# Transformer layer with gated sparse and latent attention and gated MLP

A Trainium2 kernel in Tile, and a series of changes to it. Each change is traced through the code, then its result is given.

The kernel runs 512 tokens of width 1024 through three pool scopes: `p1` builds the modulated input and the first projections, `p2` runs eight heads of each of two kinds of attention, and `p3` does the second norm and the feed-forward part. Most large matrix products take each fp32 operand as an F32R part plus a remainder, made by `split`, and add three matmuls in PSUM through `mm3`; the eight banks are shared out by the tags in `BANKS`. Most weights stream through `load_w`, whose raw, high and low tiles rotate over 5, 4 and 4 slots. The two `compress` generators are stepped inside the `gemm256` calls of `kv_group(0, ...)`, so their matmuls interleave with the key and value projections. No semaphore is written by hand: the framework orders instructions by their recorded accesses to each tile, and a slot passes on only when every accessor of its tile has finished.

## The inputs

The reference program's inputs, by name, type and shape:

~~~text
x: float32 [1, 512, 1024]
c: float32 [1, 1024]
w_ada: float32 [1, 1024, 6144]
b_ada: float32 [1, 6144]
attn_norm: float32 [1, 1024]
ffn_norm: float32 [1, 1024]
w_in: float32 [1, 1024, 5336]
nsa_q_norm: float32 [1, 128]
nsa_kc_norm: float32 [1, 128]
nsa_ks_norm: float32 [1, 128]
nsa_kw_norm: float32 [1, 128]
cmp_k_pe: float32 [1, 32, 128]
cmp_k_w1: float32 [1, 4096, 256]
cmp_k_w2: float32 [1, 256, 128]
cmp_v_pe: float32 [1, 32, 128]
cmp_v_w1: float32 [1, 4096, 256]
cmp_v_w2: float32 [1, 256, 128]
mla_cq_norm: float32 [1, 384]
mla_ckv_norm: float32 [1, 256]
w_uq: float32 [1, 384, 1536]
w_ukv: float32 [1, 256, 2048]
mla_q_norm: float32 [1, 192]
mla_k_norm: float32 [1, 192]
w_o: float32 [1, 1024, 1024]
w_up: float32 [1, 1024, 5632]
w_conv: float32 [1, 3, 5632]
b_conv: float32 [1, 5632]
w_down: float32 [1, 2816, 1024]
~~~

## The kernel

This version passes the check below. Parts that the changes do not touch are left out, as marked.

~~~python
from contextlib import ExitStack
import numpy as np
import concourse.bass as bass
import concourse.tile as tile
from concourse import mybir
from concourse._compat import with_exitstack
from concourse.masks import make_identity
F32 = mybir.dt.float32
F32R = mybir.dt.float32r
BF16 = mybir.dt.bfloat16
AF = mybir.ActivationFunctionType
ALU = mybir.AluOpType
AX = mybir.AxisListType
P = 128
S = 512
D = 1024
NT = S // P
KD = D // P
HD = 128
EPS = 1e-6
NEG = -1e30
DFF = 2816
NF = DFF // P
O_Q, O_KC, O_VC, O_KS, O_VS, O_KW, O_VW = 0, 1024, 1280, 1536, 1792, 2048, 2304
O_NG, O_CQ, O_CKV, O_KR, O_BG = 2560, 2584, 2968, 3224, 3288
QK = 192
TABW = 1793
RD = 64
LL = (0, 1, 1, 1, 2, 2, 2, 3, 3, 4, 5, 6, 7, 8, 8, 8, 8)
XS = ((0, 0, 1, 1), (1, 1, 1, 1))
@with_exitstack
def tile_hybrid_layer(
    ctx: ExitStack,
    tc: tile.TileContext,
    x, w_ada, b_ada, w_in, cmp_k_w1, cmp_v_w1, w_uq, w_ukv, w_o, w_up, w_down,
    vec_a, vec_b, vec_c, row_cq, row_ckv, row_g, cmp_w2, tab, rope_c, rope_s,
    out,
    dbg=None,
):
    nc = tc.nc
    vec, act, pool, pe = nc.vector, nc.scalar, nc.gpsimd, nc.tensor
    dma = nc.sync.dma_start
    dma2 = nc.gpsimd.dma_start
    const = ctx.enter_context(tc.tile_pool(name="const", bufs=1))
    big = ctx.enter_context(tc.tile_pool(name="big", bufs=1))
    wp = ctx.enter_context(tc.tile_pool(name="wp", bufs=1))
    pj = ctx.enter_context(tc.tile_pool(name="pj", bufs=1))
    sm = ctx.enter_context(tc.tile_pool(name="sm", bufs=4))
    ps = ctx.enter_context(tc.tile_pool(name="ps", bufs=2, space=bass.MemoryType.PSUM))
    def dump(name, ap):
        if dbg is not None and name in dbg:
            dma2(dbg[name], ap)
    BANKS = {"S": 2, "T": 2, "O": 1, "G": 2, "F": 1}
    def bank(tag):
        return ps.tile([P, 512], F32, name="ps" + tag, tag=tag, bufs=BANKS[tag])
    BIG = {"hT": 16, "U": 8, "KV": 8, "cq": 10, "q": 4, "ml": 12}
    def slot(tag, name, dtype=F32):
        return big.tile([P, 512], dtype, name=name, tag=tag, bufs=BIG[tag])
    def f(ap):
        return ap.bitcast(F32)
    def split(hi, lo, src):
        act.activation(hi, src, AF.Copy)
        vec.tensor_sub(lo, src, f(hi))
    def mm(o, lhsT, rhs, start, stop):
        pe.matmul(o, lhsT, rhs, start=start, stop=stop, skip_group_check=True)
    def mm3(o, ah, al, bh, bl, start, stop):
        mm(o, ah, bh, start, False)
        mm(o, ah, bl, False, False)
        mm(o, al, bh, False, stop)
    def raw_unit():
        return wp.tile([P, 512], F32, name="wr", tag="wr", bufs=5)
    def load_w(segs, k0, kk, raw=None):
        n = sum(g[2] for g in segs)
        assert kk * n <= 512
        raw = raw_unit() if raw is None else raw
        wh = wp.tile([P, 512], F32R, name="wh", tag="wh", bufs=4)
        wl = wp.tile([P, 512], F32R, name="wl", tag="wl", bufs=4)
        rv, hv, lv = (a[:, :kk * n].rearrange("p (k n) -> p k n", k=kk) for a in (raw, wh, wl))
        at = 0
        for src, c0, m in segs:
            dma(rv[:, :, at:at + m],
                src[k0 * P:(k0 + kk) * P, c0:c0 + m].rearrange("(k p) n -> p k n", p=P))
            at += m
        split(wh[:, :kk * n], wl[:, :kk * n], raw[:, :kk * n])
        return hv, lv
    def gemv_step(acc, w, k, init, side=False):
        if side and k == 0 and init:
            act.activation(acc, w, AF.Copy, scale=csil[:, 0:1])
        elif side:
            act.activation(w, w, AF.Copy, scale=csil[:, k:k + 1])
            pool.tensor_tensor(acc, acc, w, op=ALU.add)
        elif k == 0 and init:
            vec.tensor_scalar(acc, w, csil[:, 0:1], None, op0=ALU.mult)
        else:
            vec.scalar_tensor_tensor(acc, w, csil[:, k:k + 1], acc, op0=ALU.mult, op1=ALU.add)
    def gemv(acc, c0, init, ks=range(KD)):
        for k in ks:
            w = raw_unit()
            dma(w, w_ada[k * P:(k + 1) * P, c0:c0 + 512])
            gemv_step(acc, w, k, init, c0 < 5 * D)
    def rstd(o, ss, n, shape):
        ms = sm.tile(list(shape), F32, name="ms", tag="ms")
        vec.tensor_scalar(ms, ss, 1.0 / n, EPS, op0=ALU.mult, op1=ALU.add)
        nh = neghalf[:shape[0]]
        nh = nh.to_broadcast(list(shape)) if len(shape) == 2 else nh.unsqueeze(2).to_broadcast(list(shape))
        pool.tensor_tensor(o, ms, nh, op=ALU.pow)
    ident = const.tile([P, P], F32, name="ident")
    make_identity(nc, ident)
    identb = const.tile([P, P], BF16, name="identb")
    vec.tensor_copy(identb, ident)
    neghalf = const.tile([P, 1], F32, name="neghalf")
    vec.memset(neghalf, -0.5)
    ones = const.tile([P, P], F32, name="ones")
    vec.memset(ones, 1.0)
    fold = const.tile([P, 64], F32, name="fold")
    vec.tensor_add(fold, ident[:, 0:64], ident[:, 64:128])
    for g in range(2):
        vec.tensor_scalar(fold[:, g * 32:g * 32 + 31], fold[:, g * 32:g * 32 + 31], fold[:, g * 32 + 31:g * 32 + 32], None,
                          op0=ALU.add)
    colA = const.tile([P, 64], F32, name="colA")
    colB = const.tile([P, 76], F32, name="colB")
    gcol = const.tile([P, 1], F32, name="gcol")
    qcol = const.tile([P, 1], F32, name="qcol")
    csil = const.tile([P, KD], F32, name="csil")
    cw = const.tile([P, 4, 2 * NF], F32, name="cw")
    pe_t = colB[:, 12:76]
    mA = const.tile([P, KD], F32, name="mA")
    mS = const.tile([P, KD], F32, name="mS")
    fA = const.tile([P, KD], F32, name="fA")
    fS = const.tile([P, KD], F32, name="fS")
    maskb = const.tile([P, P], BF16, name="maskb")
    tabs = const.tile([P, TABW], F32, name="tabs")
    CT, ST = tabs[:, 0:512], tabs[:, 512:1024]
# ... lines 134 to 137 left out
    rowg = const.tile([P, 384], F32, name="rowg")
    g_mk, g_mq = rowg[:, 0:RD], rowg[:, RD:2 * RD]
    g_k = rowg[:, P:3 * P].rearrange("p (a d) -> p a d", a=2)
    gates = const.tile([P, 24, NT], F32, name="gates")
    krr = const.tile([P, NT, RD], F32, name="krr")
    krp = const.tile([P, NT, 2, RD], F32, name="krp")
    pool.memset(krp, 0.0)
    sskr = const.tile([P, NT], F32, name="sskr")
    kch = const.tile([P, 64], F32R, name="kch")
    kcl = const.tile([P, 64], F32R, name="kcl")
    vch = const.tile([32, 2, HD], F32R, name="vch")
    vcl = const.tile([32, 2, HD], F32R, name="vcl")
    hTh, hTl = [], []
    cqT, ckvT = [], []
    def gemm256(segs, post, tag="G", side=None, per=0):
        lh, ll = hTh, hTl
        bs = [bank(tag), bank(tag)]
        for u in range(4):
            wh, wl = load_w(segs, 2 * u, 2)
            for kk in range(2):
                k = 2 * u + kk
                for t in range(NT):
                    ts = slice(t * P, (t + 1) * P)
                    mm3(bs[t // 2][:, (t % 2) * 256:(t % 2 + 1) * 256], lh[k][:, ts], ll[k][:, ts],
                        wh[:, kk, :], wl[:, kk, :], t % 2 == 0 and k == 0, k == KD - 1)
            for _ in range(per):
                next(side, None)
        for th in range(2):
            post(th, bs[th])
    def rope_2x2(b, th, gain, m, name, C_t, S_t):
        qg = pj.tile([P, 512], F32, name=name, tag="qg")
        vec.tensor_mul(qg.rearrange("p (t e) -> p t e", t=m), b.rearrange("p (t e) -> p t e", t=m), gain)
        a1 = pj.tile([P, 512], F32, name="a1", tag="t1")
        a2 = pj.tile([P, 512], F32, name="a2", tag="t2")
        Cv = C_t[:, 2 * th:2 * th + 2, :].unsqueeze(2).to_broadcast([P, 2, 2, HD])
        vec.tensor_tensor(a1.rearrange("p (t h d) -> p t h d", t=2, h=2),
                          qg.rearrange("p (t h d) -> p t h d", t=2, h=2), Cv, op=ALU.mult)
        sv = S_t[:, 2 * th:2 * th + 2, :]
        vec.tensor_tensor(
            a2.rearrange("p (t h x d) -> p t h x d", t=2, h=2, x=2),
            bass.AP(tensor=qg.tensor, offset=qg.offset + 64,
                    ap=[qg.ap[0], [256, 2], [128, 2], [-64, 2], [1, 64]]),
            bass.AP(tensor=sv.tensor, offset=sv.offset, ap=[sv.ap[0], [HD, 2], [0, 2], [64, 2], [1, 64]]),
            op=ALU.mult)
        vec.tensor_add(a1, a1, a2)
        return a1
    def sumsq(b, dst):
        n = b.shape[-1]
        sq = pj.tile([P, QK], F32, name="sq", tag="sqs")
        act.activation(sq[:, 0:n], b, AF.Square, accum_out=dst)
    KV = {}
    def kv_group(g, s1=None, s2=None, tag="G"):
        Kt = {}
        for br in range(2):
            Kt[br] = (slot("KV", f"Kh{br}", F32R), slot("KV", f"Kl{br}", F32R))
        tabl = []
        def post_k(th, b):
            if not tabl:
                for src in (rope_c, rope_s):
                    tt_ = raw_unit().rearrange("p (t d) -> p t d", t=NT)
                    dma(tt_, src)
                    tabl.append(tt_)
            s4 = sm.tile([P, 4], F32, name="s4")
            for i in range(4):
                sumsq(b[:, i * HD:(i + 1) * HD], s4[:, i:i + 1])
            r4 = sm.tile([P, 4], F32, name="r4")
            rstd(r4, s4, HD, [P, 4])
            gk = g_k.rearrange("p a d -> p (a d)")[:, None, :].to_broadcast([P, 2, 256])
            a = rope_2x2(b, th, gk, 2, "kg", tabl[0], tabl[1])
            kn = pj.tile([P, 512], F32, name="kn", tag="qg")
            vec.tensor_mul(kn.rearrange("p (a d) -> p a d", a=4), a.rearrange("p (a d) -> p a d", a=4),
                           r4.unsqueeze(2).to_broadcast([P, 4, HD]))
            tr = bank("F")
            for br in range(2):
                for tt in range(2):
                    pe.transpose(tr[:, (br * 2 + tt) * P:(br * 2 + tt + 1) * P],
                                 kn[:, (tt * 2 + br) * P:(tt * 2 + br + 1) * P], ident)
            for br in range(2):
                cs = slice(th * 256, (th + 1) * 256)
                split(Kt[br][0][:, cs], Kt[br][1][:, cs], tr[:, br * 256:(br + 1) * 256])
        gemm256([(w_in, O_KS + g * P, P), (w_in, O_KW + g * P, P)], post_k, tag, s1, 4 if s1 else 0)
        V = []
        def post_v(th, b):
            vh, vl = slot("KV", f"Vh{th}", F32R), slot("KV", f"Vl{th}", F32R)
            split(vh, vl, b)
            V.append((vh, vl))
        gemm256([(w_in, O_VS + g * P, P), (w_in, O_VW + g * P, P)], post_v, "G", s2, 4 if s2 else 0)
        KV[g] = (Kt, V)
    NQ = {}
    def q_head(h):
        b = bank("G")
        for u in range(2):
            wh, wl = load_w([(w_in, O_Q + h * P, P)], 4 * u, 4)
            for kk in range(4):
                k = 4 * u + kk
                mm3(b, wh[:, kk, :], wl[:, kk, :], hTh[k], hTl[k], k == 0, k == KD - 1)
        qg = pj.tile([P, 512], F32, name="qgT", tag="qg")
        act.activation(qg, b, AF.Copy, scale=qcol)
        sq = pj.tile([P, 512], F32, name="sqT", tag="t1")
        act.activation(sq, b, AF.Square)
        sb = bank("F")
        for t in range(NT):
            mm(sb[:, t:t + 1], sq[:, t * P:(t + 1) * P], ones[:, 0:1], True, True)
        rq = sm.tile([P, NT], F32, name="rq", tag="rq")
        rstd(rq, sb[:, 0:NT], HD, [P, NT])
        a2 = pj.tile([P, 512], F32, name="a2", tag="t2")
        vec.tensor_mul(a2[0:64, :], qg[64:128, :], ST[64:128, :])
        vec.tensor_mul(a2[64:128, :], qg[0:64, :], ST[0:64, :])
        a1 = pj.tile([P, 512], F32, name="a1", tag="t1")
        vec.tensor_mul(a1, qg, CT)
        vec.tensor_add(a1, a1, a2)
        qh, ql = slot("q", "qh", F32R), slot("q", "ql", F32R)
        split(qh, ql, a1)
        NQ[h] = (qh, ql, rq)
    MQ = {}
    def mla_q_pair(p):
# ... lines 254 to 256 left out
        ss = sm.tile([P, 2, NT], F32, name="ssm", tag="ssm")
        rq = sm.tile([P, 2, NT], F32, name="rm", tag="rm")
        sl = [load_w([(w_uq, p * 384, 384)], k, 1) for k in range(3)]
        for th in range(2):
            qn = pj.tile([P, 2, 2, HD], F32, name="qn", tag="qn")
            qr = pj.tile([P, 2, 2, RD], F32, name="qr", tag="qr")
# ... lines 263 to 275 left out
            a1 = pj.tile([P, 512], F32, name="a1", tag="t1")
            a2 = pj.tile([P, 512], F32, name="a2", tag="t2")
# ... lines 278 to 302 left out
    MK = {}
    def mla_kv(h):
# ... lines 305 to 308 left out
        kraw = pj.tile([P, NT, HD], F32, name="kraw", tag="qn")
        ss = sm.tile([P, NT], F32, name="ssk", tag="ssk")
# ... lines 311 to 326 left out
        tot = sm.tile([P, NT], F32, name="tot", tag="tot")
        vec.tensor_add(tot, ss, sskr)
        rk = sm.tile([P, NT], F32, name="rk", tag="rk")
        rstd(rk, tot, QK, [P, NT])
        vec.tensor_mul(kraw, kraw, rk.unsqueeze(2).to_broadcast([P, NT, HD]))
        vec.tensor_mul(krp[:, :, h % 2, :], krr, rk.unsqueeze(2).to_broadcast([P, NT, RD]))
        tr = bank("F")
        for t in range(NT):
            pe.transpose(tr[:, t * P:(t + 1) * P], kraw[:, t, :], ident)
        split(knh, knl, tr)
        tr = bank("F")
        for t in range(NT):
            pe.transpose(tr[:, t * P:(t + 1) * P], krp[:, t].rearrange("p a d -> p (a d)"), ident)
        r0 = RD * (h % 2)
        split(krh[r0:r0 + RD, :], krl[r0:r0 + RD, :], tr[r0:r0 + RD, :])
        MK[h] = (knh, knl, krh, krl, vh, vl)
    with tc.tile_pool(name="p1", bufs=1) as p1:
        x8 = [p1.tile([P, 4, 512], F32, name=f"x{t}", tag="x8", bufs=2) for t in range(2)]
        xt = [[x8[t // 2][:, (t % 2) * 2 + i, :] for i in range(2)] for t in range(NT)]
        qs = [slot("q", f"qs{i}") for i in range(4)]
        rowsA = p1.tile([64, P], F32, name="rowsA")
        dma(rowsA, vec_a)
        for t in range(NT):
            for i in range(2):
                dma(xt[t][i], x[t * P:(t + 1) * P, i * 512:(i + 1) * 512])
        tr = bank("T")
        pe.transpose(tr[:, 0:64], rowsA, ident[0:64, 0:64])
        vec.tensor_copy(colA, tr[:, 0:64])
        cth = sm.tile([P, KD], F32, name="cth")
        act.activation(cth, colA[:, 0:8], AF.Tanh, scale=0.5)
        vec.scalar_tensor_tensor(csil, cth, 1.0, colA[:, 0:8], op0=ALU.add, op1=ALU.mult)
        vec.tensor_scalar(csil, csil, 0.5, None, op0=ALU.mult)
        ssh = sm.tile([P, NT, 2], F32, name="ssh")
        ssx = sm.tile([P, NT], F32, name="ssx")
        rsx = sm.tile([P, NT], F32, name="rsx")
        for t in range(NT):
            for i in range(2):
                scr = pj.tile([P, 512], F32, name="scr", tag="qg")
# ... lines 365 to 384 left out
        ACC = {}
        def mod_acc(j):
            if j % 2 == 0:
                acc = slot("U", "acc")
                for k in range(KD):
                    a = slot("ml", "ada")
                    dma(a.rearrange("p (s n) -> p s n", s=2),
                        w_ada[k * P:(k + 1) * P, 0:2 * D].rearrange("p (s n) -> p s n", s=2)[:, :, j * P:(j + 2) * P])
                    gemv_step(acc, a, k, True)
                for i in range(2):
                    ACC[j + i] = [acc[:, s * 256 + i * P:s * 256 + (i + 1) * P] for s in range(2)]
        def mod_cols(j):
            b = bank("T")
            for s in range(2):
                mm(b[:, s:s + 1], ACC[j][s], ones[:, 0:1], True, True)
            vec.tensor_add(mS[:, j:j + 1], b[:, 0:1], colA[:, 16 + j:17 + j])
            bp = sm.tile([P, 1], F32, name="bp")
            vec.scalar_tensor_tensor(bp, b[:, 1:2], 1.0, colA[:, 24 + j:25 + j], op0=ALU.add, op1=ALU.add)
            vec.tensor_mul(mA[:, j:j + 1], bp, colA[:, 8 + j:9 + j])
        rowsB = p1.tile([76, P], F32, name="rowsB")
# ... lines 405 to 407 left out
        w2kv = qs[2].rearrange("p (a d) -> p a d", a=4)
        late = [(rowsB, vec_b), (gcq, row_cq.to_broadcast([P, 384])), (tabs, tab),
                (gckv, row_ckv.to_broadcast([P, 256])), (rowg, row_g.to_broadcast([P, 384])),
                (w2kv, cmp_w2), (rows2, vec_c[0:88, :]), (rows3, vec_c[88:176, :])]
        def late_load(i):
            for dst, src in late[LL[i]:LL[i + 1]]:
                tc.keep_in_program_order(dma(dst, src))
        bA = [bank("G"), bank("G"), bank("S"), bank("S")]
        bF = [bank("O"), bank("F"), None]
        wk = {}
        def prep(k):
            mod_acc(k)
            mod_cols(k)
            wk[k] = (load_w([(w_in, O_NG, 408)], k, 1, slot("cq", "wr1")),
                     load_w([(w_in, O_KC, 384)], k, 1, slot("cq", "wr2")))
            late_load(k)
            h = pj.tile([P, 512], F32, name="h", tag="t1")
            act.activation(h, xnT[k], AF.Identity, scale=mA[:, k:k + 1], bias=mS[:, k:k + 1])
            hh, hl = slot("hT", f"hTh{k}", F32R), slot("hT", f"hTl{k}", F32R)
            split(hh, hl, h)
            hTh.append(hh)
            hTl.append(hl)
        prep(0)
        x_half(1)
# ... lines 432 to 450 left out
        gt = p1.tile([P, NT, 24], F32, name="gt")
        cqn, ckvn = [], []
        for t in range(NT):
            b = bA[t]
            act.activation(gt[:, t, :], b[:, 0:24], AF.Tanh, scale=0.5)
            s1 = sm.tile([P, 1], F32, name="s1")
            sq = pj.tile([P, 512], F32, name="sq", tag="t2")
            act.activation(sq[:, 0:384], b[:, 24:408], AF.Square, accum_out=s1)
            r1 = sm.tile([P, 1], F32, name="r1")
            rstd(r1, s1, 384, [P, 1])
            cn = slot("ml", f"cqn{t}")
            vec.scalar_tensor_tensor(cn[:, 0:384], b[:, 24:408], r1, gcq, op0=ALU.mult, op1=ALU.mult)
            cqn.append(cn)
        vec.tensor_scalar(gates.rearrange("p g t -> p t g"), gt, 0.5, 0.5, op0=ALU.mult, op1=ALU.add)
        for h in range(8):
            vec.tensor_mul(gates[:, 3 * h, 0:1], gates[:, 3 * h, 0:1], rowc)
        bB = [bank("G"), bank("G"), bank("S"), bank("S")]
        bV1 = bank("F")
        for k in range(KD):
            wh, wl = load_w([(w_in, O_CKV, 320), (w_in, O_VC + P, P)], k, 1)
            late_load(KD + k)
            st, sp = k == 0, k == KD - 1
            for t in range(NT):
                ts = slice(t * P, (t + 1) * P)
                mm3(bB[t][:, 0:320], hTh[k][:, ts], hTl[k][:, ts], wh[:, 0, 0:320], wl[:, 0, 0:320], st, sp)
            mm3(bV1, wh[:, 0, 320:448], wl[:, 0, 320:448], hTh[k], hTl[k], st, sp)
        kc, vc = [], []
        for g in range(2):
            b = bF[g]
            a1 = pj.tile([P, 512], F32, name="a1", tag="t1")
            a2 = pj.tile([P, 512], F32, name="a2", tag="t2")
            vec.tensor_mul(a1, b, CT)
            vec.tensor_mul(a2[0:64, :], b[64:128, :], ST[64:128, :])
            vec.tensor_mul(a2[64:128, :], b[0:64, :], ST[0:64, :])
            o = slot("U", f"kc{g}")
            vec.tensor_add(o, a1, a2)
            kc.append(o)
# ... lines 488 to 492 left out
        for t in range(NT):
            b = bB[t]
            s1 = sm.tile([P, 1], F32, name="s1")
            sq = pj.tile([P, 512], F32, name="sq", tag="t2")
            act.activation(sq[:, 0:256], b[:, 0:256], AF.Square, accum_out=s1)
            act.activation(sq[:, 256:320], b[:, 256:320], AF.Square, accum_out=sskr[:, t:t + 1])
            r1 = sm.tile([P, 1], F32, name="r1")
# ... lines 500 to 511 left out
        vec.tensor_add(krr, k1, k2)
        for src, nk, dst, nm in ((cqn, 3, cqT, "cqT"), (ckvn, 2, ckvT, "ckvT")):
            for k in range(nk):
                tr = bank("F")
                for t in range(NT):
                    pe.transpose(tr[:, t * P:(t + 1) * P], src[t][:, k * P:(k + 1) * P], ident)
                hh, hl = slot("cq", f"{nm}h{k}", F32R), slot("cq", f"{nm}l{k}", F32R)
                split(hh, hl, tr)
                dst.append((hh, hl))
        vec.tensor_scalar(g_mq, g_mq, QK ** -0.5, None, op0=ALU.mult)
        vec.tensor_copy(maskb, md)
        for i, rows in enumerate((rows2, rows3)):
            tr = bank("T")
            pe.transpose(tr[:, 0:88], rows, ident[0:88, 0:88])
            vec.tensor_copy(cw[:, 2 * i:2 * i + 2, :], tr[:, 0:88].rearrange("p (a b) -> p a b", a=2))
        def compress(src, off, w1, w2, done):
            H = bank("O")
            for b in range(2):
                X = p1.tile([P, 16, P], F32R, name="X", tag="x8", bufs=2)
                for g in range(2):
                    sv = src[g].rearrange("p (n l) -> p l n", l=16)[:, :, b:b + 31]
                    split(X[:, :, g * 32:g * 32 + 31], X[:, :, 64 + g * 32:64 + g * 32 + 31], sv)
                pb = pe_t[:, off + 16 * b:off + 16 * b + 16].unsqueeze(2).to_broadcast([P, 16, 2])
                xp = X.rearrange("p l (s g n) -> p l s g n", s=2, g=2)
                split(xp[:, :, 0, :, 31], xp[:, :, 1, :, 31], pb)
                for u in range(8):
                    wh, wl = load_w([(w1, 0, 256)], 16 * b + 2 * u, 2)
                    for l in range(2):
                        ll = 2 * u + l
                        mm(H[:, 0:256], X[:, ll, :], wh[:, l, :], b == 0 and ll == 0, False)
                        mm(H[:, 0:256], X[:, ll, :], wl[:, l, :], False, b == 1 and ll == 15)
                    yield
            hs = pj.tile([P, 512], F32, name="hs", tag="qn")
            act.activation(hs[:, 0:256], H[:, 0:256], AF.Copy)
            ht = bank("T")
            for i in range(2):
                mm(ht[:, i * 64:(i + 1) * 64], hs[:, i * P:(i + 1) * P], fold, True, True)
            th = pj.tile([P, 512], F32, name="th", tag="kr")
            act.activation(th[:, 0:128], ht[:, 0:128], AF.Tanh, scale=0.5)
            vec.scalar_tensor_tensor(th[:, 128:256], th[:, 0:128], 1.0, ht[:, 0:128], op0=ALU.add, op1=ALU.mult)
            vec.tensor_scalar(th[:, 256:384], th[:, 128:256], 0.5, None, op0=ALU.mult)
            o = bank("T")
            for g in range(2):
                for i in range(2):
                    mm(o[0:32, g * P:(g + 1) * P], th[:, 256 + i * 64 + g * 32:256 + i * 64 + g * 32 + 32],
                       w2[:, i, :], i == 0, i == 1)
            done(o[0:32, 0:256].rearrange("p (g d) -> p g d", g=2))
        def done_k(o):
            sq = pj.tile([P, 512], F32, name="sqc", tag="qn")
            sqv = sq[0:32, 0:256].rearrange("p (g d) -> p g d", g=2)
            act.activation(sqv, o, AF.Square)
            s2 = sm.tile([32, 2], F32, name="s2c")
            vec.reduce_sum(s2, sqv, axis=AX.X)
            r2 = sm.tile([32, 2], F32, name="r2c")
            rstd(r2, s2, HD, [32, 2])
            kn = pj.tile([P, 512], F32, name="kcn", tag="kr")
            knv = kn[0:32, 0:256].rearrange("p (g d) -> p g d", g=2)
            vec.tensor_mul(knv, o, r2.unsqueeze(2).to_broadcast([32, 2, HD]))
            tr = bank("T")
            for g in range(2):
                pe.transpose(tr[:, g * 32:(g + 1) * 32], knv[:, g, :], ident[0:32, 0:32])
            kt = pj.tile([P, 512], F32, name="kct", tag="kr")
            vec.tensor_scalar(kt[:, 0:64], tr[:, 0:64], colB[:, 8:9], None, op0=ALU.mult)
            split(kch, kcl, kt[:, 0:64])
        def done_v(o):
            split(vch, vcl, o)
        ck = compress(kc, 0, cmp_k_w1, w2kv[:, 0:2, :], done_k)
        cv = compress(vc, 32, cmp_v_w1, w2kv[:, 2:4, :], done_v)
        kv_group(0, ck, cv, "S")
        for _ in ck:
            pass
        for _ in cv:
            pass
        dump("hT0", f(hTh[0]))
        dump("krr", krr)
        dump("gates", gates)
        dump("kch", f(kch))
        dump("vch", f(vch))
        dump("cqT0", f(cqT[0][0]))
    def gate_acc(acc, c0, i):
        vec.memset(acc, 0.0)
        dma2(acc[0:1, :], b_ada[0:1, c0 + i * 512:c0 + (i + 1) * 512])
        gemv(acc, c0 + i * 512, False)
    def gate_out(row, acc, i):
        b = bank("F")
        mm(b, ones, acc, True, True)
        act.activation(row[:, i * 512:(i + 1) * 512], b, AF.Copy, scale=0.5)
    BG, UT = {}, {}
    q_head(0)
    with tc.tile_pool(name="p2", bufs=1) as p2:
        def bgate(i):
            b = bank("G")
            for u in range(2):
                wh, wl = load_w([(w_in, O_BG + i * P, P)], 4 * u, 4)
                for kk in range(4):
                    k = 4 * u + kk
                    mm3(b, wh[:, kk, :], wl[:, kk, :], hTh[k], hTl[k], k == 0, k == KD - 1)
            g = p2.tile([P, 512], F32, name="bg", tag="bg", bufs=2)
            act.activation(g, b, AF.Tanh, scale=0.5)
            BG[i] = g
        def pv(O, first, hf, PT, V):
            PTh, PTl = PT
            a = 2 * hf
            c0 = hf * 256
            for j in range(a + 2):
                vh, vl = V(j)
                if j <= a:
                    o, r = O[:, c0:c0 + 256], slice(j * 256, (j + 1) * 256)
                else:
                    o, r = O[:, c0 + P:c0 + 256], slice((a + 1) * 256, (a + 1) * 256 + P)
                mm3(o, vh, vl, PTh[:, r], PTl[:, r], first and j == 0, j == a + 1)
        def half(hf, qk, Kn, V, rq, gate, O, first):
# ... lines 624 to 626 left out
            Pt = p2.tile([P, 896], F32, name="Pt", tag="Pt", bufs=2)
            nm = sm.tile([P, 2], F32, name="nm", tag="nm")
# ... lines 629 to 639 left out
            nb = sm.tile([P, 2], F32, name="nb", tag="nb")
            vec.tensor_mul(nb, nm, rq[:, a:a + 2])
            sums = sm.tile([P, 2], F32, name="sums", tag="sums")
# ... lines 643 to 646 left out
            r = sm.tile([P, 2], F32, name="r", tag="r")
# ... lines 648 to 659 left out
            PTh = p2.tile([P, 896], F32R, name="PTh", tag="PTh", bufs=2)
            PTl = p2.tile([P, 896], F32R, name="PTl", tag="PTl", bufs=2)
# ... lines 662 to 669 left out
        def cmp_lane(h, qh, ql, rq, O):
# ... lines 671 to 677 left out
            sc = sm.tile([P, NT, 32], F32, name="sc", tag="sc", bufs=1)
            vec.tensor_add(sc, bv, maskc)
            nm = sm.tile([P, NT], F32, name="nmc", tag="nmc")
            vec.tensor_reduce(nm, sc, axis=AX.X, op=ALU.max, negate=True)
            nb = sm.tile([P, NT], F32, name="nbc", tag="nbc")
            vec.tensor_mul(nb, nm, rq)
            sums = sm.tile([P, NT], F32, name="sumc", tag="sumc")
            pc = sm.tile([P, NT, 32], F32, name="pc", tag="pc", bufs=1)
# ... lines 686 to 688 left out
            r = sm.tile([P, NT], F32, name="rc", tag="rc")
# ... lines 690 to 695 left out
            pth = p2.tile([P, 896], F32R, name="pth", tag="PTh", bufs=2)[0:32, 0:512]
            ptl = p2.tile([P, 896], F32R, name="ptl", tag="PTl", bufs=2)[0:32, 0:512]
            split(pth, ptl, tr[0:32, :])
            mm3(O, vch[:, g, :], vcl[:, g, :], pth, ptl, True, False)
        def nsa_head(h):
            qh, ql, rq = NQ[h]
            Kt, V = KV[h // 4]
            O = bank("O")
# ... lines 704 to 707 left out
                    def vf(j, br=br):
                        s = slice((j % 2) * 256 + br * P, (j % 2) * 256 + (br + 1) * P)
                        return V[j // 2][0][:, s], V[j // 2][1][:, s]
                    half(hf, [(qh, ql, kh, kl)], None, vf, rq, gates[:, 3 * h + 1 + br, :], O, False)
            return O
        def mla_head(h):
            qnh, qnl, qrh, qrl, rq = MQ[h // 2]
            knh, knl, krh, krl, vh, vl = MK[h]
            rs = slice(RD * (h % 2), RD * (h % 2) + RD)
            O = bank("O")
            for hf in range(2):
                half(hf, [(qnh[h % 2], qnl[h % 2], knh, knl), (qrh[rs], qrl[rs], krh[rs], krl[rs])], None,
                     lambda j: (vh[:, j * P:(j + 1) * P], vl[:, j * P:(j + 1) * P]), rq[:, h % 2, :], None, O,
                     hf == 0)
            return O
        def gemv_cols(acc, c0, dst, plus1):
            bcols = bank("F")
            for i in range(4):
                mm(bcols[:, i:i + 1], acc[:, i * P:(i + 1) * P], ones[:, 0:1], True, True)
            bc = colA[:, 16 + c0 // P:20 + c0 // P]
            if plus1:
                vec.scalar_tensor_tensor(dst, bcols[:, 0:4], 1.0, bc, op0=ALU.add, op1=ALU.add)
            else:
                vec.tensor_add(dst, bcols[:, 0:4], bc)
        def comb_a(h, Oa):
            u = slot("U", f"u{h}")
            vec.scalar_tensor_tensor(u, BG[h], 1.0, Oa, op0=ALU.add, op1=ALU.mult)
            return u
        def comb_b(h, u, Ob):
            t2 = pj.tile([P, 512], F32, name="c2", tag="kr")
            vec.scalar_tensor_tensor(t2, BG[8 + h], 1.0, Ob, op0=ALU.add, op1=ALU.mult)
            vec.tensor_add(u, u, t2)
            UT[h] = u
        ga = const.tile([P, D], F32, name="ga", tag="grow")
        for h in range(8):
# ... lines 743 to 757 left out
            if h < 6:
                acc = p2.tile([P, 512], F32, name="acc2", tag="acc2")
# ... lines 760 to 770 left out
    with tc.tile_pool(name="p3", bufs=1) as p3:
# ... lines 772 to 778 left out
        x2 = p3.tile([P, NT, D], F32, name="x2")
# ... lines 780 to 783 left out
        def norm2(th):
            xn = []
            for tt in range(2):
                t = 2 * th + tt
                hv = [p3.tile([P, 512], F32, name="xn", tag="xn", bufs=4) for _ in range(2)]
                s2 = sm.tile([P, 2], F32, name="s2")
                for i in range(2):
                    act.activation(hv[i], x2[:, t, i * 512:(i + 1) * 512], AF.Square, accum_out=s2[:, i:i + 1])
                s1 = sm.tile([P, 1], F32, name="s1")
                vec.tensor_add(s1, s2[:, 0:1], s2[:, 1:2])
                r1 = sm.tile([P, 1], F32, name="r1")
# ... lines 795 to 799 left out
            for k2 in range(4):
# ... lines 801 to 805 left out
                hf = pj.tile([P, 512], F32, name="hf", tag="t2")
# ... lines 807 to 811 left out
        for th in range(2):
            for nb in range(4):
# ... lines 814 to 824 left out
                y = pj.tile([P, 512], F32, name="y", tag="t1")
# ... lines 826 to 833 left out
        gf = const.tile([P, D], F32, name="gf", tag="grow")
        for i in range(NF):
# ... lines 836 to 841 left out
            for hs in ((slice(0, 256), slice(256, 512)) if i == 0 else (slice(0, 512),)):
                for b, ws in ff:
                    for k in range(KD):
                        wh, wl = ws[k // 4]
                        mm3(b[:, hs], wh[:, k % 4, :], wl[:, k % 4, :], h2h[k][:, hs], h2l[k][:, hs],
                            k == 0 and hs.start == 0, k == KD - 1)
            vs = []
            for half_, (b, ws) in enumerate(ff):
                j = half_ * NF + i
                v = p3.tile([P, 512], F32, name="cv", tag="xn", bufs=4)
                act.activation(v, b, AF.Identity, scale=cw[:, 2, j:j + 1], bias=cw[:, 3, j:j + 1])
                vec.scalar_tensor_tensor(v[:, 1:512], b[:, 0:511], cw[:, 1, j:j + 1], v[:, 1:512],
                                         op0=ALU.mult, op1=ALU.add)
                vec.scalar_tensor_tensor(v[:, 2:512], b[:, 0:510], cw[:, 0, j:j + 1], v[:, 2:512],
                                         op0=ALU.mult, op1=ALU.add)
                vs.append(v)
            th = pj.tile([P, 512], F32, name="sg", tag="t1")
            act.activation(th, vs[1], AF.Tanh, scale=0.5)
            vec.scalar_tensor_tensor(th, th, 1.0, vs[1], op0=ALU.add, op1=ALU.mult)
            vec.tensor_mul(th, th, vs[0])
            if 2 * i < len(tags):
                ah, al = slot(tags[2 * i], f"ah{i}", F32R), slot(tags[2 * i + 1], f"al{i}", F32R)
            else:
                ah = pj.tile([P, 512], F32R, name="axh", tag="qg")
                al = pj.tile([P, 512], F32R, name="axl", tag="kr")
            split(ah, al, th)
            aT.append((ah, al))
            if i in (4, 10):
                acc = p3.tile([P, 512], F32, name="acc3", tag="acc3")
                gate_acc(acc, 5 * D, i // 6)
                gate_out(gf, acc, i // 6)
        for nh in range(2):
            cs = slice(nh * 512, (nh + 1) * 512)
            bs = [bank(s) for s in (("O", "F", "T", "T") if nh == 0 else ("G", "G", "S", "S"))]
            for k in range(NF):
                wh, wl = load_w([(w_down, nh * 512, 512)], k, 1)
                ah, al = aT[k]
                for t in range(NT):
                    ts = slice(t * P, (t + 1) * P)
                    mm3(bs[t], ah[:, ts], al[:, ts], wh[:, 0, :], wl[:, 0, :], k == 0, k == NF - 1)
            for t in range(NT):
                y = pj.tile([P, 512], F32, name="yo", tag=("t1", "t2")[t % 2])
# ... lines 884 to 888 left out
    def cs(dim):
        half = dim // 2
        inv = (10000.0 ** (-np.arange(half, dtype=np.float64) * 2.0 / dim)).astype(np.float32)
        ang = (pos[:, None] * inv[None, :]).astype(np.float64)
        return np.cos(ang).astype(np.float32), np.sin(ang).astype(np.float32)
    def tok(a):
        return np.ascontiguousarray(a.reshape(NT, P, -1).transpose(1, 0, 2))
# ... lines 896 to 915 left out
_ORDER = ['x', 'w_ada', 'b_ada', 'w_in', 'cmp_k_w1', 'cmp_v_w1', 'w_uq', 'w_ukv', 'w_o', 'w_up', 'w_down',
          'vec_a', 'vec_b', 'vec_c', 'row_cq', 'row_ckv', 'row_g', 'cmp_w2', 'tab', 'rope_c', 'rope_s']
def _arrays(inputs):
    g = {n: np.ascontiguousarray(v).reshape(v.shape[1:] if n != 'c' else v.shape) for n, v in inputs.items()}
    def rows(*names):
        return np.concatenate([g[n].reshape(-1, P) for n in names], 0)
# ... lines 922 to 934 left out
    a.update(_shape_constants())
    return {n: np.ascontiguousarray(a[n]) for n in _ORDER}
def kernel(**inputs):
    import concourse.bacc as bacc
    from concourse.bass_utils import run_bass_kernel_spmd
    nc = bacc.Bacc("TRN2", target_bir_lowering=False, num_devices=1)
    arrays, args = {}, []
    for name, a in _arrays(inputs).items():
        arrays[f"in_{name}_dram"] = a
        args.append(nc.dram_tensor(f"in_{name}_dram", a.shape, mybir.dt.from_np(a.dtype), kind="ExternalInput").ap())
    args.append(nc.dram_tensor("out_0_dram", (S, D), F32, kind="ExternalOutput").ap())
    with tile.TileContext(nc, schedule_with_timeline_sim=True) as tc:
        tile_hybrid_layer(tc, *args)
    r = run_bass_kernel_spmd(nc, [arrays], core_ids=[0])
    return r.results[0]["out_0_dram"].reshape(1, S, D)
~~~

## The check

Each version is built for the chip and then run in the instruction-level simulator with its race detector on. The run must end, and the outputs must be finite and agree with the reference within bounds. A version can fail by a data race (a PSUM bank conflict among them), a semaphore race, a deadlock, NaN or inf, wrong values, a read of memory that it has not written, or a refusal by the build. The simulator fills memory that was never written with NaN and refuses most reads of bytes that still belong to an earlier tile. Tile gives a tile its slot at its first write; tiles of one tag take their slots in the order in which the code first writes them, while other ready work may be reordered; a deadlock over slots is found when the kernel is built.

## Change 1, to the kernel above

~~~diff
--- before.py
+++ after.py
@@ -83,13 +83,8 @@
             at += m
         split(wh[:, :kk * n], wl[:, :kk * n], raw[:, :kk * n])
         return hv, lv
-    def gemv_step(acc, w, k, init, side=False):
-        if side and k == 0 and init:
-            act.activation(acc, w, AF.Copy, scale=csil[:, 0:1])
-        elif side:
-            act.activation(w, w, AF.Copy, scale=csil[:, k:k + 1])
-            pool.tensor_tensor(acc, acc, w, op=ALU.add)
-        elif k == 0 and init:
+    def gemv_step(acc, w, k, init):
+        if k == 0 and init:
             vec.tensor_scalar(acc, w, csil[:, 0:1], None, op0=ALU.mult)
         else:
             vec.scalar_tensor_tensor(acc, w, csil[:, k:k + 1], acc, op0=ALU.mult, op1=ALU.add)
@@ -97,7 +92,7 @@
         for k in ks:
             w = raw_unit()
             dma(w, w_ada[k * P:(k + 1) * P, c0:c0 + 512])
-            gemv_step(acc, w, k, init, c0 < 5 * D)
+            gemv_step(acc, w, k, init)
     def rstd(o, ss, n, shape):
         ms = sm.tile(list(shape), F32, name="ms", tag="ms")
         vec.tensor_scalar(ms, ss, 1.0 / n, EPS, op0=ALU.mult, op1=ALU.add)
@@ -149,9 +144,9 @@
     vcl = const.tile([32, 2, HD], F32R, name="vcl")
     hTh, hTl = [], []
     cqT, ckvT = [], []
-    def gemm256(segs, post, tag="G", side=None, per=0):
-        lh, ll = hTh, hTl
-        bs = [bank(tag), bank(tag)]
+    def gemm256(segs, post, lhs=None, side=None, per=0):
+        lh, ll = lhs or (hTh, hTl)
+        bs = [bank("G"), bank("G")]
         for u in range(4):
             wh, wl = load_w(segs, 2 * u, 2)
             for kk in range(2):
@@ -186,7 +181,7 @@
         sq = pj.tile([P, QK], F32, name="sq", tag="sqs")
         act.activation(sq[:, 0:n], b, AF.Square, accum_out=dst)
     KV = {}
-    def kv_group(g, s1=None, s2=None, tag="G"):
+    def kv_group(g, s1=None, s2=None):
         Kt = {}
         for br in range(2):
             Kt[br] = (slot("KV", f"Kh{br}", F32R), slot("KV", f"Kl{br}", F32R))
@@ -215,13 +210,13 @@
             for br in range(2):
                 cs = slice(th * 256, (th + 1) * 256)
                 split(Kt[br][0][:, cs], Kt[br][1][:, cs], tr[:, br * 256:(br + 1) * 256])
-        gemm256([(w_in, O_KS + g * P, P), (w_in, O_KW + g * P, P)], post_k, tag, s1, 4 if s1 else 0)
+        gemm256([(w_in, O_KS + g * P, P), (w_in, O_KW + g * P, P)], post_k, None, s1, 4 if s1 else 0)
         V = []
         def post_v(th, b):
             vh, vl = slot("KV", f"Vh{th}", F32R), slot("KV", f"Vl{th}", F32R)
             split(vh, vl, b)
             V.append((vh, vl))
-        gemm256([(w_in, O_VS + g * P, P), (w_in, O_VW + g * P, P)], post_v, "G", s2, 4 if s2 else 0)
+        gemm256([(w_in, O_VS + g * P, P), (w_in, O_VW + g * P, P)], post_v, None, s2, 4 if s2 else 0)
         KV[g] = (Kt, V)
     NQ = {}
     def q_head(h):
@@ -577,7 +572,7 @@
             split(vch, vcl, o)
         ck = compress(kc, 0, cmp_k_w1, w2kv[:, 0:2, :], done_k)
         cv = compress(vc, 32, cmp_v_w1, w2kv[:, 2:4, :], done_v)
-        kv_group(0, ck, cv, "S")
+        kv_group(0, ck, cv)
         for _ in ck:
             pass
         for _ in cv:
@@ -943,7 +938,7 @@
         arrays[f"in_{name}_dram"] = a
         args.append(nc.dram_tensor(f"in_{name}_dram", a.shape, mybir.dt.from_np(a.dtype), kind="ExternalInput").ap())
     args.append(nc.dram_tensor("out_0_dram", (S, D), F32, kind="ExternalOutput").ap())
-    with tile.TileContext(nc, schedule_with_timeline_sim=True) as tc:
+    with tile.TileContext(nc) as tc:
         tile_hybrid_layer(tc, *args)
     r = run_bass_kernel_spmd(nc, [arrays], core_ids=[0])
     return r.results[0]["out_0_dram"].reshape(1, S, D)
~~~

The change moves all of `gemv_step` to the Vector engine, replaces `gemm256`'s `tag` with `lhs` so that every call accumulates in the "G" banks, and drops `schedule_with_timeline_sim`. Two things are to be checked: whether the two "G" banks are released by `post_k` before the V call needs them, and whether `acc` receives its initial value and every product in order.

`gemm256` calls `bank("G")` twice and `BANKS` gives "G" 2 slots, so the K call holds both, and the V call's first matmul into each must wait. The readers of a K bank are four `sumsq` activations and the `vec.tensor_mul` that opens `rope_2x2`; after it `post_k` works from `qg`. For `th` = 1 that multiply needs the one "qg" slot, which goes from the first half's `qg` to its `kn` and is freed by four transposes into an "F" bank. None of these steps reads anything of the V call, so both banks come free and no circle closes.

`gate_acc` writes `acc` by `vec.memset`, puts the bias in row 0 by `dma2`, and runs `gemv` with `init` False: eight `vec.scalar_tensor_tensor` steps. With `init` True, `vec.tensor_scalar` writes all of `acc` at `k == 0` and seven steps follow. Each step reads the `acc` that the one before wrote, which is a recorded dependency under any schedule, so no product is lost or taken early.

Verdict: it passes the check.

Result: the version passed the check.

## Change 2, on top of change 1

~~~diff
--- before.py
+++ after.py
@@ -26,7 +26,6 @@
 QK = 192
 TABW = 1793
 RD = 64
-LL = (0, 1, 1, 1, 2, 2, 2, 3, 3, 4, 5, 6, 7, 8, 8, 8, 8)
 XS = ((0, 0, 1, 1), (1, 1, 1, 1))
 @with_exitstack
 def tile_hybrid_layer(
@@ -109,9 +108,6 @@
     vec.memset(ones, 1.0)
     fold = const.tile([P, 64], F32, name="fold")
     vec.tensor_add(fold, ident[:, 0:64], ident[:, 64:128])
-    for g in range(2):
-        vec.tensor_scalar(fold[:, g * 32:g * 32 + 31], fold[:, g * 32:g * 32 + 31], fold[:, g * 32 + 31:g * 32 + 32], None,
-                          op0=ALU.add)
     colA = const.tile([P, 64], F32, name="colA")
     colB = const.tile([P, 76], F32, name="colB")
     gcol = const.tile([P, 1], F32, name="gcol")
@@ -336,8 +332,9 @@
         split(krh[r0:r0 + RD, :], krl[r0:r0 + RD, :], tr[r0:r0 + RD, :])
         MK[h] = (knh, knl, krh, krl, vh, vl)
     with tc.tile_pool(name="p1", bufs=1) as p1:
-        x8 = [p1.tile([P, 4, 512], F32, name=f"x{t}", tag="x8", bufs=2) for t in range(2)]
-        xt = [[x8[t // 2][:, (t % 2) * 2 + i, :] for i in range(2)] for t in range(NT)]
+        def p2k(name, dtype=F32):
+            return p1.tile([P, 512], dtype, name=name, tag="p2k", bufs=8)
+        xt = [[p2k(f"x{t}_{i}") for i in range(2)] for t in range(NT)]
         qs = [slot("q", f"qs{i}") for i in range(4)]
         rowsA = p1.tile([64, P], F32, name="rowsA")
         dma(rowsA, vec_a)
@@ -405,7 +402,7 @@
                 (gckv, row_ckv.to_broadcast([P, 256])), (rowg, row_g.to_broadcast([P, 384])),
                 (w2kv, cmp_w2), (rows2, vec_c[0:88, :]), (rows3, vec_c[88:176, :])]
         def late_load(i):
-            for dst, src in late[LL[i]:LL[i + 1]]:
+            for dst, src in late[i:i + 1]:
                 tc.keep_in_program_order(dma(dst, src))
         bA = [bank("G"), bank("G"), bank("S"), bank("S")]
         bF = [bank("O"), bank("F"), None]
@@ -463,7 +460,6 @@
         bV1 = bank("F")
         for k in range(KD):
             wh, wl = load_w([(w_in, O_CKV, 320), (w_in, O_VC + P, P)], k, 1)
-            late_load(KD + k)
             st, sp = k == 0, k == KD - 1
             for t in range(NT):
                 ts = slice(t * P, (t + 1) * P)
@@ -522,19 +518,27 @@
         def compress(src, off, w1, w2, done):
             H = bank("O")
             for b in range(2):
-                X = p1.tile([P, 16, P], F32R, name="X", tag="x8", bufs=2)
+                n = 32 - b
+                Xs = [p2k("X", F32R).rearrange("p (l m) -> p l m", l=4) for _ in range(4)]
                 for g in range(2):
-                    sv = src[g].rearrange("p (n l) -> p l n", l=16)[:, :, b:b + 31]
-                    split(X[:, :, g * 32:g * 32 + 31], X[:, :, 64 + g * 32:64 + g * 32 + 31], sv)
-                pb = pe_t[:, off + 16 * b:off + 16 * b + 16].unsqueeze(2).to_broadcast([P, 16, 2])
-                xp = X.rearrange("p l (s g n) -> p l s g n", s=2, g=2)
-                split(xp[:, :, 0, :, 31], xp[:, :, 1, :, 31], pb)
+                    tmp = pj.tile([P, 512], F32, name="xtmp", tag="qn")
+                    tv = tmp.rearrange("p (l n) -> p l n", l=16)
+                    if b:
+                        pool.memset(tv[:, :, 31:32], 0.0)
+                    sv = src[g].rearrange("p (n l) -> p l n", l=16)[:, :, b:32]
+                    pb = pe_t[:, off + 16 * b:off + 16 * b + 16].unsqueeze(2).to_broadcast([P, 16, n])
+                    vec.tensor_add(tv[:, :, 0:n], sv, pb)
+                    for h in range(4):
+                        X = Xs[h]
+                        split(X[:, :, g * 32:(g + 1) * 32], X[:, :, 64 + g * 32:64 + (g + 1) * 32],
+                              tv[:, h * 4:(h + 1) * 4, :])
                 for u in range(8):
                     wh, wl = load_w([(w1, 0, 256)], 16 * b + 2 * u, 2)
                     for l in range(2):
                         ll = 2 * u + l
-                        mm(H[:, 0:256], X[:, ll, :], wh[:, l, :], b == 0 and ll == 0, False)
-                        mm(H[:, 0:256], X[:, ll, :], wl[:, l, :], False, b == 1 and ll == 15)
+                        X = Xs[ll // 4][:, ll % 4, :]
+                        mm(H[:, 0:256], X, wh[:, l, :], b == 0 and ll == 0, False)
+                        mm(H[:, 0:256], X, wl[:, l, :], False, b == 1 and ll == 15)
                     yield
             hs = pj.tile([P, 512], F32, name="hs", tag="qn")
             act.activation(hs[:, 0:256], H[:, 0:256], AF.Copy)
~~~

The change has `compress` add `pe_t` to the windows before splitting them into four `p2k` tiles, drops the `fold` adjustment, and loads one `late` entry per `prep`. Two things are to be checked: whether `tmp`, `hs`, `Xs` and `H` can all get their slots in code order without a cycle, and whether each valid window receives its `pe_t` contribution exactly once.

`ck` is stepped 16 times in the K call and stops at its last `yield`, so `cv` runs its 16 steps before `ck` reaches `hs`. Tag "O" has 1 slot: `cv`'s `H` waits for the copy of `ck`'s `H` into `hs`. Tag "qn" has 1 slot: `hs` comes behind `cv`'s four `tmp` tiles. Each `tmp` is freed by its `split` calls into `Xs`. Of the 8 "p2k" slots, `cv`'s first four tiles take those of `ck`'s first half and the next four those of its second half, freed by `ck` matmuls into the `H` that already owns "O". The chain ends there, so no circle forms.

For half `b`, column `j` of `tv`, for `j` below `n`, holds token `16 * (j + b) + l` plus `pe_t` column `off + 16 * b + l`, and it meets weight block `16 * b + ll`. Over `b` = 0, 1 every one of the 32 positions of windows 0 to 30 gets its term once. `fold` now adds only high row and low row, 64 apart, so nothing is added again.

Verdict: it passes the check.

Result: the version passed the check.

## Change 3, on top of change 2

~~~diff
--- before.py
+++ after.py
@@ -26,6 +26,7 @@
 QK = 192
 TABW = 1793
 RD = 64
+LL = (0, 0, 0, 0, 0, 0, 0, 1, 2, 4, 5, 6, 7, 8, 8, 8, 8)
 XS = ((0, 0, 1, 1), (1, 1, 1, 1))
 @with_exitstack
 def tile_hybrid_layer(
@@ -402,7 +403,7 @@
                 (gckv, row_ckv.to_broadcast([P, 256])), (rowg, row_g.to_broadcast([P, 384])),
                 (w2kv, cmp_w2), (rows2, vec_c[0:88, :]), (rows3, vec_c[88:176, :])]
         def late_load(i):
-            for dst, src in late[i:i + 1]:
+            for dst, src in late[LL[i]:LL[i + 1]]:
                 tc.keep_in_program_order(dma(dst, src))
         bA = [bank("G"), bank("G"), bank("S"), bank("S")]
         bF = [bank("O"), bank("F"), None]
@@ -460,6 +461,7 @@
         bV1 = bank("F")
         for k in range(KD):
             wh, wl = load_w([(w_in, O_CKV, 320), (w_in, O_VC + P, P)], k, 1)
+            late_load(KD + k)
             st, sp = k == 0, k == KD - 1
             for t in range(NT):
                 ts = slice(t * P, (t + 1) * P)
~~~

The change has `late_load` follow a new table `LL`, which starts the loads at `prep(6)` and spreads all but the first two over the `O_CKV` loop through added calls. Two things are to be checked: whether `rowsB` is loaded before the code that reads it, and whether `tabs` is loaded before every read of its contents, `rowc` and `CT` included.

`LL` begins with seven zeros, so `late_load(0)` to `late_load(5)` take the empty slice `late[0:0]`, and `late_load(6)` takes `late[0:1]`, the `rowsB` entry. The printed uses of `colB`, namely `pe_t` in `compress` and `colB[:, 8:9]` in `done_k`, stand after both load loops. This place is not where the version breaks.

`late_load(7)` takes `late[1:2]`, which is `gcq`. `tabs` is `late[2]`, and it falls in `late[2:4]`, selected by `LL[8]` and `LL[9]`. Index 8 is `late_load(KD + k)` with `k` = 0, in the first pass of the `O_CKV` loop. Above that loop stands `vec.tensor_mul(gates[:, 3 * h, 0:1], gates[:, 3 * h, 0:1], rowc)`, run for eight heads, and `rowc`, defined in the lines left out after `CT, ST`, is one of the views of `tabs`, whose 1793 columns go beyond the 1024 of `CT` and `ST`.

At that multiply `tabs` has no writer, so nothing makes it wait; the DMA traced afterwards is ordered behind it as a write after a read. The multiply reads bytes of `tabs` never written. `CT` is read after the loop and is loaded by then. Those gates would be scaled by bytes that no instruction had written.

Verdict: it reads memory that it has not written, or goes out of bounds.

Result: the version read memory that it had not written, or went out of bounds.

~~~text
RuntimeError: Attempt to read data for sbuf tensor tabs_97 (id: 22) accessed memory that's uninitialized
~~~

## Change 4, on top of change 2

~~~diff
--- before.py
+++ after.py
@@ -26,6 +26,7 @@
 QK = 192
 TABW = 1793
 RD = 64
+LL = (0, 1, 1, 1, 2, 2, 2, 3, 3, 4, 5, 6, 7, 8, 8, 8, 8)
 XS = ((0, 0, 1, 1), (1, 1, 1, 1))
 @with_exitstack
 def tile_hybrid_layer(
@@ -402,7 +403,7 @@
                 (gckv, row_ckv.to_broadcast([P, 256])), (rowg, row_g.to_broadcast([P, 384])),
                 (w2kv, cmp_w2), (rows2, vec_c[0:88, :]), (rows3, vec_c[88:176, :])]
         def late_load(i):
-            for dst, src in late[i:i + 1]:
+            for dst, src in late[LL[i]:LL[i + 1]]:
                 tc.keep_in_program_order(dma(dst, src))
         bA = [bank("G"), bank("G"), bank("S"), bank("S")]
         bF = [bank("O"), bank("F"), None]
@@ -460,6 +461,7 @@
         bV1 = bank("F")
         for k in range(KD):
             wh, wl = load_w([(w_in, O_CKV, 320), (w_in, O_VC + P, P)], k, 1)
+            late_load(KD + k)
             st, sp = k == 0, k == KD - 1
             for t in range(NT):
                 ts = slice(t * P, (t + 1) * P)
~~~

The change has `late_load` take slices of `late` from a table `LL`, and calls it in the `O_CKV` loop too, so the eight loads spread over both loops. Two things are to be checked: whether `tabs` is loaded before the first read of its contents, `rowc` included, and whether `gckv`, `rowg`, `w2kv`, `rows2` and `rows3` are each loaded before their first reads.

`tabs` is `late[2]`. `LL[6]` is 2 and `LL[7]` is 3, so `late_load(6)` takes `late[2:3]` and the DMA is issued inside `prep(6)`. The `O_CKV` loop indexes `hTh[k]` up to 7, which `prep` fills, and the `prep` calls stand above `gt`. The multiply of `gates` by `rowc` stands below `gt`, and the reads of `CT` and `ST` for `kc` stand below the `O_CKV` loop. Each of them therefore finds `tabs` with a recorded writer and waits for that DMA.

`LL` has 17 entries, never falls, and runs from 0 to 8, so indices 0 to 15 select every entry of `late` once and `LL[16]` is the last one used. `gckv`, `rowg`, `w2kv`, `rows2` and `rows3` come at indices 8 to 12, in passes 0 to 4 of the `O_CKV` loop. The normalisation of `b[:, 0:256]`, the scaling of `g_mq`, the transposes of `rows2` and `rows3`, and `w2[:, i, :]` in `compress` all follow that loop. Each of these reads comes after its load and waits for it.

Verdict: it passes the check.

Result: the version passed the check.
